# A change to a kernel

A Trainium2 kernel in Tile. Each change is traced through the code before it is run; then its result is given, and at the end why.

## The inputs

From the reference program:

~~~python
D_MODEL = 1024
BATCH = 1
SEQ = 1024
DEPTH = 1
CHUNK = 64
N_META = 16
EPS = 1e-6
NEG = -1e30
ML_HEADS = 4
ML_DQK = 128
ML_DV = 256
ML_CONV = 4
GATE_CAP = 15.0
RT_HEADS = 4
RT_DQK = 128
RT_DV = 256
ROPE_BASE = 10000.0
D_MIX = ML_HEADS * ML_DV + RT_HEADS * RT_DV
COLUMN_SIZES = (
    ML_HEADS * ML_DQK,
    ML_HEADS * ML_DQK,
    ML_HEADS * ML_DV,
    ML_HEADS * ML_DV,
    ML_HEADS,
    ML_HEADS,
    RT_HEADS * RT_DQK,
    RT_HEADS * RT_DQK,
    RT_HEADS * RT_DV,
    RT_HEADS * RT_DV,
)
D_IN = sum(COLUMN_SIZES)
D_FF = 2816
FFN_CONV = 3
kernel_name = "hymba_mlstm_retention_convffn"
_drawn_inputs = setup_inputs
def setup_inputs(seed: int = 0) -> dict:
    key = jax.random.key(seed)
    ks = jax.random.split(key, 20)
    f32 = jnp.float32
    nrm = lambda k, s, sc: jax.random.normal(k, s, f32) * sc
    return {
        "x": nrm(ks[0], (BATCH, SEQ, D_MODEL), 1.0),
        "meta_tokens": nrm(ks[1], (N_META, D_MODEL), 1.0),
        "norm_mix_g": 1.0 + nrm(ks[2], (DEPTH, D_MODEL), 0.02),
        "w_in": nrm(ks[3], (DEPTH, D_MODEL, D_IN), D_MODEL ** -0.5),
        "ml_conv_w": nrm(ks[4], (DEPTH, ML_CONV, 2 * ML_HEADS * ML_DQK), ML_CONV ** -0.5),
        "ml_b_i": nrm(ks[5], (DEPTH, ML_HEADS), 0.1),
        "ml_b_f": jnp.linspace(3.0, 6.0, ML_HEADS, dtype=f32)[None, :] + nrm(ks[6], (DEPTH, ML_HEADS), 0.1),
        "ml_norm_g": 1.0 + nrm(ks[7], (DEPTH, ML_HEADS * ML_DV), 0.02),
        "rt_norm_g": 1.0 + nrm(ks[8], (DEPTH, RT_HEADS * RT_DV), 0.02),
        "w_out": nrm(ks[9], (DEPTH, D_MIX, D_MODEL), D_MIX ** -0.5),
        "norm_ffn_g": 1.0 + nrm(ks[10], (DEPTH, D_MODEL), 0.02),
        "w_up": nrm(ks[11], (DEPTH, D_MODEL, D_FF), D_MODEL ** -0.5),
        "w_gate": nrm(ks[12], (DEPTH, D_MODEL, D_FF), D_MODEL ** -0.5),
        "ffn_conv_w": nrm(ks[13], (DEPTH, FFN_CONV, D_FF), FFN_CONV ** -0.5),
        "w_down": nrm(ks[14], (DEPTH, D_FF, D_MODEL), D_FF ** -0.5),
        "norm_final_g": 1.0 + nrm(ks[15], (D_MODEL,), 0.02),
    }
def setup_inputs(seed=0):
    import zlib
    import numpy as np
    out = dict(_drawn_inputs(seed))
    spreads = {}
    factors = {'ml_b_i': 64.0,
     'ml_norm_g': 81.505,
     'rt_norm_g': 77.357,
     'norm_ffn_g': 12.533,
     'norm_final_g': 23.495}
    for name, (base, spread) in spreads.items():
        noise = np.random.default_rng([zlib.crc32(name.encode()), seed]).standard_normal(out[name].shape)
        drawn = base * np.exp(spread * noise) if base else spread * noise
        out[name] = __import__('jax').numpy.asarray(drawn.astype(out[name].dtype))
    for name, factor in factors.items():
        out[name] = (out[name] * factor).astype(out[name].dtype)
    return out
~~~

## The kernel

This version passes the check below. Parts that the changes do not touch are left out, as marked.

~~~python
import math
from contextlib import ExitStack
import numpy as np
import concourse.bass as bass
import concourse.tile as tile
from concourse import mybir
from concourse._compat import with_exitstack
F32 = mybir.dt.float32
F32R = mybir.dt.float32r
AF = mybir.ActivationFunctionType
ALU = mybir.AluOpType
PS = bass.MemoryType.PSUM
DR = bass.MemoryType.DRAM
P = 128
D = 1024
KB = D // P
META = 16
SEQ = 1024
T = META + SEQ
KEEP = 14
H = 4
ORDER = [4, 0, 1, 2, 3, 5, 6, 7]
HF = ORDER[0]
DV = 256
FF = 2816
NFB = FF // P
NPAIR = NFB // 2
KD = NFB // 2
HB = 4 * P
XW = SEQ // 2 + 2
EPS = 1e-6
NEG = -1e30
KSCALE = 128.0 ** -0.5
UN = 4 * 264
CH = [(0, META)] + [(META + i * P, P) for i in range(SEQ // P)]
NCH = len(CH)
R36 = NCH * H
PIECES = [(0, 400, (0, 1, 2, 3)), (400, 784, (4, 5, 6)), (784, 1040, (7, 8))]
WMAX = 400
def piece_of(c):
    for i, (_, _, cs) in enumerate(PIECES):
        if c in cs:
            return i
def log_gamma():
    return np.log1p(-np.exp2(-(5.0 + np.arange(H, dtype=np.float64))))
V_MIX, V_FFN, V_FIN, V_MLG, V_RTG, V_CONV, V_FCONV, V_BI, V_BF = 0, 8, 16, 24, 32, 40, 72, 138, 139
V_N = 140
C_ID, C_M01, C_GV, C_GV0, C_EPS = 0, 128, 256, 260, 264
C_N = 268
@with_exitstack
def body(ctx, tc, h_in, vecs, cst, mask_in, rot, w_v0, w_v, w_fm, w_out, w_up, w_gate, w_down, out):
    nc = tc.nc
    lg = log_gamma()
    per = ctx.enter_context(tc.tile_pool(name="per", bufs=1))
    wraw = ctx.enter_context(tc.tile_pool(name="wraw", bufs=2))
    wsp = ctx.enter_context(tc.tile_pool(name="wsp", bufs=3))
    tmp = ctx.enter_context(tc.tile_pool(name="tmp", bufs=2))
    ps = ctx.enter_context(tc.tile_pool(name="ps", bufs=1, space=PS))
    dram = ctx.enter_context(tc.tile_pool(name="dram", bufs=1, space=DR))
    def after(later, first):
        tc.add_manual_dep(later.ins, first.ins.name, mybir.DependencyInfo(mybir.DependencyClass.NoSync, mybir.DependencyReason.DATA),
                          reason="order")
    last = {}
    V, G = nc.vector, nc.gpsimd
    vec = per.tile([P, V_N], F32, name="vec")
    cs = per.tile([P, C_N], F32, name="cs")
    resid = per.tile([P, KB, T], F32, name="resid")
    upool = ctx.enter_context(tc.tile_pool(name="upool", bufs=1))
    ublk = [tuple(upool.tile([P, 2 * T], F32R, tag=f"u{x}{i}", name=f"u{x}{i}") for x in "hl") for i in range(4)]
    uh, ul = ([ublk[kb // 2][x][:, (kb % 2) * T:(kb % 2 + 1) * T] for kb in range(KB)] for x in (0, 1))
    accseg = ExitStack()
    accp = accseg.enter_context(tc.tile_pool(name="accp", bufs=1, side="right"))
    acc = accp.tile([P, 2, D], F32, name="acc")
    mm = accp.tile([P, 2 * 8, 2], F32, name="mm")
    rring = []
    mixed = ExitStack()
    mxp = mixed.enter_context(tc.tile_pool(name="mxp", bufs=1, side="right"))
    mxd = [dram.tile([P, SEQ], F32, name=f"mxd{i}") for i in range(16)]
    epsc = per.tile([P, 1], F32, name="epsc")
    Rb = per.tile([P, T], F32, name="Rb")
    ident = cs[:, C_ID:C_ID + P]
    NP = [(0, 144), (144, 400), (400, 784), (784, 1040)]
    nc.scalar.dma_start(vec, vecs)
    for kb in (0, 4):
# ... lines 85 to 87 left out
    PSB = {"pp": 3, "sA": 2, "num": 1, "upd": 1, "tr": 1}
    def pp(name, tag="pp"):
        return ps.tile([P, 512], F32, tag=tag, name=name, bufs=PSB[tag])
# ... lines 91 to 93 left out
    for _ in range(10):
        nc.tensor.matmul(pz, still[:, :P], still, start=True, stop=True)
    units = []
    ready = {}
    issued, loaded, raws = [0], [0], {}
    def unit(key, src, n):
        units.append((key, src, n))
    def raw_tile(nm):
        return wraw.tile([P, UN], F32, tag="raw", name="raw_" + nm)
    def split_tiles(nm):
        return [wsp.tile([P, UN], F32R, tag=t, name=f"{t}_{nm}") for t in ("hi", "lo")]
    def load(upto):
        while loaded[0] < min(upto, len(units)):
            key, src = units[loaded[0]][:2]
            loaded[0] += 1
            if callable(src):
                continue
            n = units[loaded[0] - 1][2]
            raws[key] = raw = raw_tile("_".join(str(k) for k in key))
            sub = 2 if key[:2] == ("v", HF) else 1
            cuts = [n * i // sub for i in range(sub + 1)]
            for c0, c1 in zip(cuts, cuts[1:]):
                last["raw"] = nc.sync.dma_start(raw[:, c0:c1], src[:, c0:c1])
    def issue(upto):
        while issued[0] < min(upto, len(units)):
# ... lines 119 to 121 left out
            if callable(u[1]):
                ready[u[0]] = u[1]()
                continue
            key, src, n = u
            raw = raws.pop(key)
            sub = 2 if key[:2] == ("v", HF) else 1
            cuts = [n * i // sub for i in range(sub + 1)]
            hi, lo = split_tiles("_".join(str(k) for k in key))
            for c0, c1 in zip(cuts, cuts[1:]):
                m = (nc.scalar.copy(hi[:, c0:c1], raw[:, c0:c1]),
                     nc.vector.tensor_tensor(lo[:, c0:c1], raw[:, c0:c1], hi[:, c0:c1].bitcast(F32), ALU.subtract))
                if key[0] == "v":
                    last["hi"] = m[0]
                last["w" + key[0]] = m
                y = "v" if key[0] == "q" else "ko" if key[1] == HF and key[0] in "ko" else "kw" if key[0] == "v" and key[2] == 0 else None
                if y in last:
                    for x, y in zip(m, last[y]):
                        after(x, y)
            ready[key] = (hi, lo, raw)
    order = {}
    def need(key, ahead, loads=0):
        if not order:
            order.update({u[0]: i for i, u in enumerate(units)})
        issue(order[key] + 1 + ahead)
        if loads:
            load(order[key] + 1 + loads)
        return ready[key]
    def u_v(h):
        for half in range(2):
            if h == HF:
                unit(("v", h, half), w_v0[half], 4 * 264)
            else:
                unit(("v", h, half), w_v[h - (h > HF), half], 4 * 256)
    def u_f(h, kind):
        j = {"q": 0, "k": 1, "o": 2}[kind]
        for b in range(2 if kind == "o" else 1):
            unit((kind, h, b), w_fm[h, j + b], D)
    def last_two(k, raw=None):
        raw = accp.tile([P, 2 * HB], F32, tag=f"rr{k % 2}", name=f"raw_m{k}") if raw is None else raw
        nc.sync.dma_start(raw[:, :D], w_out[k])
        for t in range(2):
            if k != 2 * HF:
                nc.vector.scalar_tensor_tensor(acc[:, t], raw[:, :D], mm[:, k, t:t + 1], acc[:, t], ALU.mult, ALU.add)
            else:
                nc.vector.tensor_scalar(acc[:, t], raw[:, :D], mm[:, k, t:t + 1], None, ALU.mult)
    sums = {(g, st, k): dram.tile([P, 2 * HB], F32, name=f"ws{g}{st}_{k}") for g, n in (("w", 8), ("d", KD)) for st in ("65", "73") for k in range(n)}
    def wsum(g, k):
        src, n = (w_out, 8) if g == "w" else (w_down, KD)
        w11, w21, w12, w22 = (src[k + n * kb, :, mb * HB:(mb + 1) * HB].rearrange("p (i j) -> p i j", i=1) for kb in range(2) for mb in range(2))
        x65, x73 = (sums[g, st, k].rearrange("p (i j) -> p i j", j=HB) for st in ("65", "73"))
        both = lambda v: v.to_broadcast([P, 2, HB])
        for x in (x65, x73):
            after(nc.sync.dma_start(x, both(w21)), last["raw"])
        for x, v in ((x65, both(w22)), (x73, both(w11)), (x65[:, 0:1], w11), (x73[:, 0:1], w22), (x73[:, 0:1], w12)):
            nc.gpsimd.dma_start(x, v, accum_op=ALU.add)
    def wsum_next():
        if wsums:
            wsum(*wsums.pop(0))
    wsums = [(g, k) for g, n in (("w", 8), ("d", KD)) for k in range(n)]
    def u_m(h):
        for b in range(2):
            units.append((("m", h, b), lambda k=2 * h + b: last_two(k)))
    u_v(HF)
    u_f(HF, "q")
    u_f(HF, "k")
    for i, h in enumerate(ORDER):
        u_f(h, "o")
        if i:
            u_m(ORDER[i - 1])
        if h < 7:
            u_v(ORDER[i + 1])
            u_f(ORDER[i + 1], "q")
            u_f(ORDER[i + 1], "k")
    fraws = {}
    fseq = [(kind, i) for i in range(NPAIR) for kind in ("up", "ga")]
    fsrc = {"up": w_up, "ga": w_gate}
    def fetch(u):
        if u >= len(fseq) or u in fraws or len(fpool) < 2 and u:
            return
        kind, i = fseq[u]
        r = []
        for j in range(2):
            nm = f"{kind}{i}_{j}"
            t = raw_tile(nm) if u % 2 == 0 else fpool[1].tile([P, 2 * HB], F32, tag="fraw", name="fraw_" + nm, bufs=2)
            last["raw"] = nc.sync.dma_start(t[:, :2 * HB], fsrc[kind][i, j])
            r.append((t[:, :HB], t[:, HB:2 * HB], t[:, :2 * HB]))
        fraws[u] = r
    def fsplit(nm, srcs):
        return wsplit(*split_tiles(nm), srcs)
    def wsplit(hi, lo, srcs):
        o = 0
        for x in srcs:
            n = x.shape[1]
            last["ws"] = nc.scalar.copy(hi[:, o:o + n], x)
            nc.vector.tensor_tensor(lo[:, o:o + n], x, hi[:, o:o + n].bitcast(F32), ALU.subtract)
            o += n
        return hi, lo
    def fstep(u, s):
        kind, i = fseq[u]
        nm = f"{kind}{i}_{s}"
# ... lines 222 to 229 left out
        if s == 1:
            s1 = fpool[0].tile([P, HB], F32, tag="s1", name=f"s1_{u}", bufs=1)
# ... lines 232 to 241 left out
    for u, s in fu:
        units.append((fseq[u] + (s,), lambda u=u, s=s: fstep(u, s)))
    def gained(kb, t0, t1, gcol, dve=False):
        g = vec[:, gcol + kb:gcol + kb + 1]
        if dve:
            nc.vector.tensor_scalar(uh[kb][:, t0:t1], resid[:, kb, t0:t1], g, None, ALU.mult)
        else:
            nc.scalar.activation(uh[kb][:, t0:t1], resid[:, kb, t0:t1], AF.Copy, scale=g)
        return nc.vector.scalar_tensor_tensor(ul[kb][:, t0:t1], resid[:, kb, t0:t1], g, uh[kb][:, t0:t1].bitcast(F32), ALU.mult, ALU.subtract)
    def rps(nm, tag):
        return pp(nm, tag) if tag != "y" else fps(nm, tag)
    def rms(ss, t0, t1, nm, col, rb, ptags=("tr", "num"), more=(), sq=None, behind=None):
# ... lines 254 to 263 left out
        if "v8" in last:
            after(last.pop("v8"), x)
        i0 = 1 if subs[0][1] < P else 0
        for w, j0, j1 in ([(subs[0][1], 0, 1)] if i0 else []) + ([(P, i0, ns)] if i0 < ns else []):
            if sq is not None:
                nc.vector.tensor_scalar(sq[:w, j0:j1], pc[:w, j0:j1], 1.0 / D, EPS, ALU.mult, ALU.add)
            last["root"] = nc.scalar.activation(col[:w, j0:j1], pc[:w, j0:j1], AF.Sqrt, bias=epsc[:w], scale=1.0 / D)
            last["inv"] = nc.vector.reciprocal(col[:w, j0:j1], col[:w, j0:j1])
        pr = rps("pr" + nm, ptags[1])
        x = max(0, n - 512)
        for i, (o, w) in enumerate(subs):
            dst = pr[:, o - x:o - x + w] if o >= x else pc[:, 8:8 + w]
            last["pr"] = nc.tensor.matmul(dst, col[:w, i:i + 1].to_broadcast([w, P]), ident[:w, :w], start=True, stop=True)
        if x:
            nc.scalar.copy(rb[:, :x], pc[:, 8:8 + x])
        if rb is not None:
            nc.scalar.copy(rb[:, x:], pr[:, :n - x])
        return pr[:, :n - x]
    mix = ExitStack()
    st = mix.enter_context(tc.tile_pool(name="st", bufs=1))
    wk = mix.enter_context(tc.tile_pool(name="wk", bufs=2))
    cols = st.tile([P, 3, R36], F32, name="cols")
    dec = st.tile([P, R36], F32, name="dec")
    sigs = [st.tile([P, 2, PIECES[1][1] - KEEP], F32, name="sig"), mxp.tile([P, 2, T - PIECES[2][0]], F32, name="sig2")]
    def sig(b, p):
        t0, t1, _ = PIECES[p]
        return sigs[1][:, b] if p == 2 else sigs[0][:, b, max(t0, KEEP) - KEEP:t1 - KEEP]
    gts = st.tile([P, 2, NCH, H], F32, name="gts")
    nc.gpsimd.memset(gts[:, :, 0, :], 0.0)
    scr = dram.tile([2, R36, P], F32, name="scr")
    Rc = st.tile([P, NCH], F32, name="Rc")
    Rs = st.tile([P, NCH], F32, name="Rs")
    for x in (Rc, Rs):
        nc.gpsimd.memset(x[:, 0:1], 1.0)
    Rg, Rk, Re = (st.tile([P, H, NCH], F32, name=x) for x in ("Rg", "Rk", "Re"))
    ug = st.tile([P, KB, 32], F32, name="ug")
    mask = st.tile([P, P], F32, name="mask")
    A1 = st.tile([P, T], F32, name="A1")
    A2 = st.tile([P, T], F32, name="A2")
    qT = st.tile([P, T], F32, name="qT", tag="qT")
    kT = st.tile([P, T], F32, name="kT", tag="kT")
    vh = st.tile([P, NCH, DV + 2], F32R, name="vh")
    vl = st.tile([P, NCH, DV + 2], F32R, name="vl")
# ... lines 307 to 310 left out
    nc.gpsimd.memset(vh[:, :, DV:DV + 1].bitcast(F32), 1.0)
    def v_evac(h, c, L, src):
        r = Rc[:L, c:c + 1] if h < H else Rg[:L, h - H, c:c + 1]
        x = nc.scalar.activation(vh[:L, c, :DV], src[:L, :DV], AF.Copy, scale=r)
        last["v"] = x, nc.vector.scalar_tensor_tensor(vl[:L, c, :DV], src[:L, :DV], r, vh[:L, c, :DV].bitcast(F32), ALU.mult, ALU.subtract)
        if h == HF:
            nc.vector.tensor_scalar(gts[:L, :, c, :], src[:L, DV:DV + 8].rearrange("p (a b) -> p a b", a=2), Rc[:L, c:c + 1], None, ALU.mult)
    def v_group(h, c, tag="pp"):
        t0, L = CH[c]
        nv = 264 if h == HF else 256
        U = [need(("v", h, i), (2 if c > 3 else 1) - i, 3 - i) for i in range(2)]
        pv = pp(f"pv{h}_{c}", tag)
        if c == 0:
            for i in range(2):
                for j in range(4):
                    nc.tensor.matmul(pv[32 * j:32 * j + 32, :nv], ug[:, 4 * i + j, :], U[i][2][:, j * nv:(j + 1) * nv],
                                     start=i == 0, stop=i == 1, tile_position=(0, 32 * j))
            t = wk.tile([P, WMAX], F32, tag="cv", name=f"v0_{h}", bufs=2)[:META]
            nc.scalar.copy(t[:, :nv], pv[:META, :nv])
            for j in range(1, 4):
                nc.vector.tensor_tensor(t[:, :nv], pv[32 * j:32 * j + META, :nv], t[:, :nv], ALU.add)
            return lambda: v_evac(h, 0, META, t)
        for kb in range(KB):
            hi, lo, _ = U[kb // 4]
            o = (kb % 4) * nv
            a, b = uh[kb][:, t0:t0 + L], ul[kb][:, t0:t0 + L]
            x = nc.tensor.matmul(pv[:L, :nv], a, hi[:, o:o + nv], start=kb == 0, stop=False)
            y = {(7, 3): ("turn", HF, 0, 0), (8, 0): ("turn", HF, 0, 1), (8, 3): "n5"}.get((c, kb)) if h == ORDER[1] else None
            if y:
                after(x, last[y])
            nc.tensor.matmul(pv[:L, :nv], a, lo[:, o:o + nv], start=False, stop=False)
            x = nc.tensor.matmul(pv[:L, :nv], b, hi[:, o:o + nv], start=False, stop=kb == KB - 1)
            if h == HF and c == NCH - 1 and kb == 1:
                last["v8"] = x
        if h == HF:
            last["end"] = x
        return lambda: v_evac(h, c, L, pv)
    def fm_mms(pt, U, t0, t1, behind=None):
        hi, lo, _ = U
        n = t1 - t0
        for kb in range(KB):
            a, b = hi[:, kb * P:(kb + 1) * P], lo[:, kb * P:(kb + 1) * P]
            x = nc.tensor.matmul(pt[:, :n], a, uh[kb][:, t0:t1], start=kb == 0, stop=False)
            if behind and kb == 0:
                after(x, behind)
            nc.tensor.matmul(pt[:, :n], a, ul[kb][:, t0:t1], start=False, stop=False)
            x = nc.tensor.matmul(pt[:, :n], b, uh[kb][:, t0:t1], start=False, stop=kb == KB - 1)
        return x
    halo = {}
    def qk_group(h, kind, p, tag="pp", behind=None):
# ... lines 361 to 365 left out
        U = need((kind, h, 0), 2)
        pt = pp(f"p{kind}{h}_{p}", tag)
        x = fm_mms(pt, U, t0, t1, behind)
        if h == HF:
            last["end"] = x
        dst = (qT if kind == "q" else kT)[:, t0:t1]
        raw = wk.tile([P, WMAX + 4], F32, tag="rawp", name=f"r{kind}{h}_{p}", bufs=2)
        if h < H:
            if p == 0:
                nc.vector.memset(raw[:, :3], 0.0)
            else:
                pr, pn = halo[kind]
                nc.vector.tensor_copy(raw[:, :3], pr[:, pn:pn + 3])
            halo[kind] = (raw, n)
            last["qk"] = nc.vector.tensor_tensor(raw[:, 3:3 + n], pt[:, :n], Rb[:, t0:t1], ALU.mult)
            w = V_CONV + ((0 if kind == "q" else H) + h) * 4
            cv = wk.tile([P, WMAX], F32, tag="cv", name=f"cv{kind}{h}_{p}", bufs=2)
# ... lines 383 to 393 left out
    def o_group(h, b, p):
# ... lines 395 to 397 left out
        U = need(("o", h, b), 4 if b and p and h not in (HF, 7) else 2)
        pt = pp(f"po{h}_{b}_{p}")
# ... lines 400 to 403 left out
        if h < H:
            after(x, last["silu"])
        last["gate"] = x
    def gates():
        nrow = [0]
        nsm = [0]
        def row(nm):
            i = nrow[0]
            nrow[0] += 1
            return (A1, A2)[i // 8][:R36, (i % 8) * P:(i % 8 + 1) * P]
        def small(p, n):
            i = nsm[0]
            nsm[0] += n
            return A2[:p, 6 * P + i:6 * P + i + n]
        pg = ps.tile([P, 512], F32, tag="sA", name="pg", bufs=2)
# ... lines 419 to 446 left out
        pe = ps.tile([P, 512], F32, tag="sA", name="pe", bufs=2)
        nc.tensor.transpose(pe[0:1, 0:R36], b[:, P - 1:P], ident[:R36, :R36])
        nc.tensor.transpose(pe[0:1, 64:64 + R36], ce, ident[:R36, :R36])
        be = small(1, R36)
# ... lines 451 to 464 left out
        pf = ps.tile([P, 512], F32, tag="sA", name="pf", bufs=2)
# ... lines 466 to 481 left out
        pt = ps.tile([P, 512], F32, tag="sA", name="pt", bufs=2)
# ... lines 483 to 492 left out
        src = scr.rearrange("x (c h) t -> x h c t", h=H)
# ... lines 494 to 499 left out
    def exps(h):
        m = mask
        a = A1[:, META:].rearrange("p (c t) -> p c t", t=P)
        nc.gpsimd.tensor_tensor(A1[:, :META], A1[:, :META], m[:, :META], ALU.add)
        nc.gpsimd.tensor_tensor(a, a, m.rearrange("p (o t) -> p o t", o=1).to_broadcast([P, NCH - 1, P]), ALU.add)
        for c in range(NCH):
            t0, L = CH[c]
            after(nc.scalar.activation(A1[:, t0:t0 + L], A1[:, t0:t0 + L], AF.Exp, bias=cols[:, 0, c * H + h:c * H + h + 1]), last["norm"])
    HALF = SEQ // 2
    QT = HALF // 2
    def mm3s(pt, a, x, first, last):
        n = len(a)
        m = []
        for k in range(n):
            (ah, al), (xh_, xl_) = a[k], x[k]
            m.append(nc.tensor.matmul(pt, ah, xh_, start=first and k == 0, stop=False, skip_group_check=True))
            mid = nc.tensor.matmul(pt, ah, xl_, start=False, stop=False, skip_group_check=True)
            m.append(nc.tensor.matmul(pt, al, xh_, start=False, stop=last and k == n - 1, skip_group_check=True))
        return m[0], m[-1], mid
    def rsplit(x, tiles, late=False, minus=False):
        hi, lo = (t[:, :x.shape[1]] for t in tiles)
        if minus:
            m = nc.scalar.mul(hi, x, -1.0), V.scalar_tensor_tensor(lo, x, -1.0, hi.bitcast(F32), ALU.mult, ALU.subtract)
        else:
            m = nc.scalar.copy(hi, x), V.tensor_tensor(lo, x, hi.bitcast(F32), ALU.subtract)
        if late:
            behind(m)
        else:
            last["rsplit"] = m
        return hi, lo
    def behind(m):
        for x, y in zip(m, last["rsplit"]):
            after(x, y)
    def half_of(u, o):
        return tuple(y[:, o * HB:(o + 1) * HB] for y in u)
    class Seven:
        QUARTER = {"1": (0, 0), "2": (1, 0), "4": (1, 1)}
        GIVE = {"1": [("x", 0, 0)], "2": [("y", 0, 0)], "4": [("x", 4, 0)], "65": [("x", 0, 1), ("y", 4, 1)], "73": [("x", 4, 1), ("y", 0, 1)]}
        def __init__(self, nm, kn, wd, order, base, raw, rt, wlast, rlast, bank, wfour=None, seq=()):
            self.wfour, self.seq, self.four, self.nread, self.nload = wfour, seq, {}, 0, 0
            self.nm, self.kn, self.wd, self.order, self.base = nm, kn, wd, order, base
            self.raw, self.rt, self.wlast, self.rlast, self.newbank = raw, rt, wlast, rlast, bank
            self.steps = [(st, k) for st in order for k in range(kn)]
            self.act, self.draws, self.ops, self.banks, self.late, self.w = {}, {}, {}, {}, {}, None
# ... lines 544 to 562 left out
        def pre4(self, t):
            k = self.steps[t][1]
            x = self.draws[t]["w"]
            for i in range(x.shape[1] // HB):
                self.four[t + i] = wsplit(*self.wfour(k + i), [x[:, i * HB:(i + 1) * HB]])
            self.read(t, True)
        def read(self, t, four=False):
            st, k = self.steps[t]
            if self.seq and (four or st != "4" and (st not in self.QUARTER or k % 2 == (st == self.order[-1]))):
                self.nread += 1
                self.pump()
        def pump(self):
            while self.nload < min(self.nread + 4, len(self.seq)):
                self.load(self.seq[self.nload])
                self.nload += 1
        def tsum(self, i, k):
            a, b, c = {1: ("A1", "B1", "A1"), 3: ("B1", "B1", "B2")}[i]
            x = V.tensor_tensor(self.act[a, k], self.act[b, k], self.act[c, k], ALU.subtract)
            if self.nm == "w" and i == 3 and k > 5:
                after(x, last["mix", 2])
            return x
# ... lines 584 to 623 left out
        def rhalf(self, k, half):
            x = self.act["A2" if self.order[-1] == "2" else "A1", k][:, half * QT:(half + 1) * QT]
            return rsplit(x, self.rlast(k) if half else self.rt(self.order[-1], k, 0), half and self.nm == "d")
        def bank(self, b, j, new=False):
            if new or (b, j) not in self.banks:
                self.banks[b, j] = self.newbank(f"p{self.nm}{b}{j}", b, j)
            return self.banks[b, j]
        def mms(self, t):
            st, k = self.steps[t]
            for w, r, b in self.ops[t]:
                n = r[0].shape[1]
                fresh = k == 0 and (st in "12" or st == "65" and b == "y")
                end = k == self.kn - 1 and (st in ("73", "2") and b == "y" or st == "4")
                for j in range(4):
                    m = mm3s(self.bank(b, j, fresh and st == self.order[-1])[:, :n], [tuple(y[:, j * P:(j + 1) * P] for y in w)], [r], fresh, end)
                    if (self.nm, st, k, b) == ("w", "65", 1, "x"):
                        after(m[2], last["turn"])
        def rs(self, j, half):
            return resid[:, j, self.base + half * HALF:self.base + (half + 1) * HALF]
        def give(self, st):
            for b, j0, half in self.GIVE[st]:
                for j in range(4):
                    x = self.rs(j + j0, half)
                    V.tensor_tensor(x, x, self.banks[b, j], ALU.add if j0 or st == "2" else ALU.subtract)
        def last_quarter(self, i, done):
# ... lines 649 to 653 left out
            for j in range(4):
                pt = self.banks[b, j][:, i * QT:(i + 1) * QT]
                if i:
                    last["end"] = mm3s(pt, [tuple(y[:, j * P:(j + 1) * P] for y in self.ops[T0 + k][0][0]) for k in range(self.kn)], r, st == "2", True)[1]
                m = j + 4 * (st == "4")
                x = resid[:, m, self.base + i * QT:self.base + (i + 1) * QT]
                V.tensor_tensor(x, pt, x, ALU.add)
                done(m)
    MA, MB = KEEP, KEEP + HALF
    wslots = {}
    def wact(q, k):
        i = ("A1", "B1", "B2", "A2").index(q) * 2 + k // 4
        if i not in wslots:
            wslots[i] = upool.tile([P, 2 * T], F32, tag=f"u{'hl'[i % 2]}{i // 2}", name=f"wa{i}")
        x = wslots[i][:, k % 4 * HB:(k % 4 + 1) * HB]
        mixw.act[q, k] = x
        return x
    def wlate(i, dt=F32R):
        if ("late", i) not in wslots:
            wslots["late", i] = upool.tile([P, 2 * T], dt, tag=f"u{'hl'[i % 2]}{i // 2}", name=f"wl{i}")
        return wslots["late", i]
# ... lines 675 to 677 left out
    def wdraw(st, nm):
        if st == "1" or nm in ("w65_0", "w65_1", "w65_2", "w65_3"):
            return raw_tile(nm)
        if not wdraws:
            wdraws.extend(fpool[0].tile([P, 4 * XW], F32, tag=f"x{x}5", name=f"wd{x}", bufs=1) for x in "hl")
        i = wcount["draw"] % 4
        wcount["draw"] += 1
        return wdraws[i // 2][:, i % 2 * 2 * HB:(i % 2 + 1) * 2 * HB]
    def wr(st, k, j):
# ... lines 687 to 694 left out
        else:
            t = fpool[1].tile([P, 2 * HB], F32R, tag="fraw", name=f"wr{st}_{k}{j}", bufs=2)
# ... lines 697 to 699 left out
    def four(x, i):
        if ("four", x, i) not in wslots:
            tag = f"x{x}{(2, 6)[i]}"
            wslots["four", x, i] = fpool[0].tile([P, 4 * XW], F32R, name="w4" + tag, tag=tag, bufs=1)
        return wslots["four", x, i]
    def wbank(nm, b, j):
        return pp(nm, ("pp", "pp", "pp", "upd")[j] if b == "x" else ("sA", "sA", "num", "tr")[j])
    mixw = Seven("w", 8, w_out, ("1", "65", "73", "4", "2"), MA, wdraw, wr,
                 lambda k: tuple(wlate(2 + 2 * (k // 4) + x)[:, k % 4 * HB:(k % 4 + 1) * HB] for x in (0, 1)),
                 lambda k: tuple(wlate(x)[:, k * QT:(k + 1) * QT] for x in (0, 1)), wbank,
                 lambda k: tuple(four(x, k // 4)[:, k % 4 * HB:(k % 4 + 1) * HB] for x in "hl"),
                 [0, 2, 4, 6] + list(range(8, 16)) + [u for k in (0, 2, 4, 6) for u in (16 + k, 17 + k, 24 + k)] + [32, 34, 36, 38])
    pre = {}
    state = {}
    outs = {}
    def split(src, n, nm, tag):
        nb = 1 if tag == "S" else 2
        hi = wk.tile([P, n], F32R, tag=tag + "h", name=f"{nm}h", bufs=nb)
        lo = wk.tile([P, n], F32R, tag=tag + "l", name=f"{nm}l", bufs=nb)
        nc.scalar.copy(hi, src)
        last["lo"] = nc.vector.tensor_tensor(lo, src, hi.bitcast(F32), ALU.subtract)
        return hi, lo
    def scan_a(h, c):
        t0, L = CH[c]
        q, k = qT[:, t0:t0 + L], kT[:, t0:t0 + P]
        s = ps.tile([P, 512], F32, tag="sA", name=f"s{h}_{c}", bufs=2)
        nc.tensor.matmul(s[:, :L], k, q, start=True, stop=True)
        ptf = wk.tile([P, P], F32, tag="pt", name=f"pt{h}_{c}", bufs=2)
        more = c < NCH - 1
        kw = qd = None
        if more:
            nc.tensor.transpose(s[:, P:2 * P], k, ident)
            kh = wk.tile([P, P], F32R, tag="kwh", name=f"kwh{h}_{c}", bufs=2)
            kl = wk.tile([P, P], F32R, tag="kwl", name=f"kwl{h}_{c}", bufs=2)
            kw = (kh, kl)
        if h < H:
            nc.vector.tensor_tensor(ptf[:, :L], s[:, :L], A1[:, t0:t0 + L], ALU.mult)
            if more:
                w = cols[:, 1, c * H + h:c * H + h + 1]
                kw0 = (nc.scalar.activation(kh, s[:, P:2 * P], AF.Copy, scale=w),
                       nc.vector.scalar_tensor_tensor(kl, s[:, P:2 * P], w, kh.bitcast(F32), ALU.mult, ALU.subtract))
            if c:
                qf = wk.tile([P, P], F32, tag="qd", name=f"qd{h}_{c}", bufs=1)
                nc.vector.tensor_tensor(qf, q, A2[:, t0:t0 + L], ALU.mult)
                qd = split(qf, P, f"qd{h}_{c}", "qd")
        else:
            nc.vector.scalar_tensor_tensor(ptf[:, :L], s[:, :L], Rk[:, h - H, c:c + 1], cs[:, C_M01:C_M01 + L], ALU.mult, ALU.mult)
            if more:
                kw0 = (nc.scalar.activation(kh, s[:, P:2 * P], AF.Copy, scale=Rc[:, c:c + 1]),
                       nc.vector.scalar_tensor_tensor(kl, s[:, P:2 * P], Rc[:, c:c + 1], kh.bitcast(F32), ALU.mult, ALU.subtract))
            if c:
                qd = split(q, P, f"qd{h}_{c}", "qd")
        pt = split(ptf[:, :L], L, f"pt{h}_{c}", "pt")
        pre[c] = (pt, kw, qd)
        if c == 0:
            last["kw"] = kw0
    def mm3(out, a, b, start, stop):
        nc.tensor.matmul(out, a[0], b[0], start=start, stop=False)
        nc.tensor.matmul(out, a[0], b[1], start=False, stop=False)
        return nc.tensor.matmul(out, a[1], b[0], start=False, stop=stop)
    def scan_b(h, c):
        L = CH[c][1]
        p = piece_of(c)
        slot = PIECES[p][2].index(c)
        nv = DV + 2 if h < H else DV
        pt, kw, qd = pre.pop(c)
        v = (vh[:, c, :nv], vl[:, c, :nv])
        if slot == 0:
            if h == 7 and p:
                base = (A1, A2)[p - 1][:, :4 * (DV + 2)].rearrange("p (i v) -> p i v", i=4)
            else:
                base = mxp.tile([P, 4, DV + 2], F32, tag="num", name=f"num{h}_{p}", bufs=1)
            mv = mxp.tile([P, 4, 2], F32, tag="mv", name=f"mv{h}_{p}", bufs=2)
            num = [base[:, i] for i in range(4)]
            outs[p] = (num, mv, base)
            if p == 0:
                nc.vector.memset(mv[:, 0, :], 1.0)
                if h < H:
                    nc.vector.memset(num[0][:, DV:DV + 1], 1.0)
        num, mv, _ = outs[p]
        one_bank = h == 7 and c > 6
        pn = ps.tile([P, 512], F32, tag="num", name=f"n{h}_{c}") if one_bank else None
        if c < NCH - 1:
            up = pn[:, DV:] if one_bank else ps.tile([P, 512], F32, tag="upd", name=f"u{h}_{c}")
            mm3(up[:, :nv], kw, v, True, True)
        pn = pn if one_bank else ps.tile([P, 512], F32, tag="num", name=f"n{h}_{c}")
        mm3(pn[:L, :nv], pt, v, True, c == 0)
        if c:
            x = mm3(pn[:L, :nv], qd, tuple(x[:, :nv] for x in state["S"]), False, True)
            if (h, c) == (HF, 5):
                last["n5"] = x
        nd = DV + 1 if h < H else DV
        x = nc.scalar.copy(num[slot][:L, :nd], pn[:L, :nd])
        if c == 6:
            last["copy"] = x
        if c < NCH - 1:
            C = wk.tile([P, DV + 2], F32, tag="C", name=f"C{h}_{c}", bufs=2)
            if c == 0:
                nc.vector.tensor_copy(C[:, :nv], up[:, :nv])
            else:
                r = c * H + h
                d = dec[:, r:r + 1] if h < H else float(np.exp(lg[h - H] * P))
                nc.vector.scalar_tensor_tensor(C[:, :nv], state["C"][:, :nv], d, up[:, :nv], ALU.mult, ALU.add)
            state["C"] = C
            state["S"] = split(C[:, :nv], nv, f"S{h}_{c}", "S")
        sb = wk.tile([P, 6], F32, tag="bn", name=f"bn{h}_{c}", bufs=2)
        nc.vector.bn_stats(sb[:L], num[slot][:L, :DV])
        nc.vector.bn_aggr(mv[:L, slot, :], sb[:L])
    def post_steps(h, p):
# ... lines 809 to 811 left out
        def stats():
            num, mv, base = outs.pop(p)
            z = mxp.tile([P, 4], F32, tag="z", name=f"z{h}_{p}", bufs=2)
# ... lines 815 to 820 left out
            else:
                nc.vector.tensor_tensor(z[:, :n], mv[:, 0:n, 1], Re[:, h - H, chs[0]:chs[0] + n], ALU.add)
            x = last["root"] = nc.scalar.activation(z[:, :n], z[:, :n], AF.Sqrt)
            if h < 7:
                after(x, last["gate"])
            nc.vector.reciprocal(z[:, :n], z[:, :n])
            nc.vector.scalar_tensor_tensor(mv[:, 0:n, 1], mv[:, 0:n, 0], -1.0, z[:, :n], ALU.mult, ALU.mult)
            for i, c in enumerate(chs):
                L = CH[c][1]
                last["norm"] = nc.scalar.activation(num[i][:L, :DV], num[i][:L, :DV], AF.Identity, bias=mv[:L, i, 1:2], scale=z[:L, i:i + 1])
            m["num"] = num
        def turn(b, tr):
            for i, c in enumerate(chs):
                c0, L = CH[c]
                last["turn"] = last["turn", h, p, b] = nc.tensor.transpose(tr[:, c0 - t0:c0 - t0 + L], m["num"][i][:L, b * P:(b + 1) * P], ident[:L, :L])
        def half(b):
            if (h, p) != (7, 2):
                tr = ps.tile([P, 512], F32, tag="tr", name=f"tr{h}_{p}_{b}")
                turn(b, tr)
            else:
                if b == 0:
                    m["tr"] = ps.tile([P, 512], F32, tag="tr", name="tr7_2")
                    for i in range(2):
                        turn(i, m["tr"][:, i * (t1 - t0):])
                tr = m["tr"][:, b * (t1 - t0):]
            a0 = max(t0, KEEP)
# ... lines 847 to 849 left out
            def mix_into(dst, x0, x1):
                x = last["mix", p] = nc.vector.scalar_tensor_tensor(dst, tr[:, x0 - t0:x1 - t0], vec[:, g:g + 1], sig(b, p)[:, x0 - a0:x1 - a0], ALU.mult, ALU.mult)
                if h == 7:
                    last.setdefault(("mix", p, b), x)
            if h == 7:
                for q, o in (("A2", MA), ("B2", MB)):
# ... lines 856 to 868 left out
    def ab(h, c):
        def f():
            if c + 1 < NCH:
                scan_a(h, c + 1)
            scan_b(h, c)
        return f
# ... lines 875 to 896 left out
    def first_sums(i):
        t0, t1 = NP[i]
        n = t1 - t0
        ss = accp.tile([P, 2 * HB], F32, tag="rr0", name=f"ssa{t0}")
        q = [x[:, :2 * n] for x in ((kT[:, 2 * n:], kT) if i == 3 else (qT, kT)) + (sigs[0][:, 0], sigs[0][:, 1])]
        for kb in range(KB):
# ... lines 903 to 918 left out
    def first_norm(i, ss, behind=None):
        t0, t1 = NP[i]
        c0, c1 = min(chunks[i]), max(chunks[i]) + 1
        rms(ss, t0, t1, f"a{t0}", Rc[:, c0:c1], Rb[:, t0:t1], ptags=("tr", "tr"), sq=Rs[:, c0:c1], behind=behind)
        if i == 0:
            nc.vector.tensor_tensor(Rg[:META, 0, 0:1], Rc[:META, 0:1], cs[:META, C_GV0:C_GV0 + 1], ALU.mult)
        nc.vector.tensor_scalar(Rg[:, 0, max(c0, 1):c1], Rc[:, max(c0, 1):c1], cs[:, C_GV:C_GV + 1], None, ALU.mult)
        for f in evacs[i]:
            f()
    low, added, ends = {}, {}, {}
    for i, (t0, t1) in enumerate(NP):
        for kb in range(KB):
# ... lines 931 to 967 left out
    first = mxp.tile([P, HB], F32, name="first")
    for i, h in enumerate(ORDER):
        if h == 7:
            nc.sync.dma_start(first, mxd[0][:, :HB])
        A = lambda c, h=h: (lambda: scan_a(h, c))
        B = lambda c, h=h: ab(h, c)
# ... lines 974 to 987 left out
    TA, TB = KEEP, KEEP + XW - 2
    blocks = {}
    def xb(i):
        return blocks[i]
    def xput(i, k, j0, j1, src, g=None):
        hi, lo = (x[:, k, j0:j1] for x in xb(i))
        if g is None:
            last["xc"] = nc.scalar.copy(hi, src)
            return V.tensor_tensor(lo, src, hi.bitcast(F32), ALU.subtract)
        else:
            nc.scalar.activation(hi, src, AF.Copy, scale=g)
            return V.scalar_tensor_tensor(lo, src, g, hi.bitcast(F32), ALU.mult, ALU.subtract)
    def xsingle(kb, t0, t1, half):
        g = vec[:, V_FFN + kb:V_FFN + kb + 1]
        i, o = ((kb // 4, TA), (2 if kb >= 4 else 6, TB))[half]
        return xput(i, kb % 4, t0 - o, t1 - o, resid[:, kb, t0:t1], g)
    def ftile(nm):
        return fp.tile([P, XW + 2], F32, tag="f", name=nm, bufs=5)
    def xtile(nm, n):
        xcount[0] += 1
        if xcount[0] % 2:
            xcount[1] = spare_out(nm)
        return xcount[1][:, (1 - xcount[0] % 2) * (QT + 2):][:, :n]
    def spare_out(nm):
        return fp2.tile([P, XW + 2], F32, tag="xc", name=nm, bufs=2)
# ... lines 1013 to 1029 left out
    def ctile(nm, dt=F32):
        return fp2.tile([P, HB], dt, tag="cv", name=nm, bufs=6)
    rings = {"x": ["pp", "pp", "pp", "upd"], "y": ["sA", "sA", "num", "tr"]}
    def fps(nm, tag):
        ring = rings["x" if tag == "x" else "y"]
        ring.append(ring.pop(0))
        return pp(nm, ring[-1])
    stream = dram.tile([P, KB, SEQ], F32, name="stream")
    def norm_tasks(t0, t1, mbs=range(KB), first=True):
        n = t1 - t0
        ss = Rb[:, t0:t1]
        def one(mb):
            dst = ss if first and mb == mbs[0] else (ftile(f"sqb{t0}_{mb}") if n > QT else fp.tile([P, QT], F32, tag="sqb", name=f"sqb{t0}_{mb}", bufs=2))[:, :n]
            nc.scalar.activation(dst, resid[:, mb, t0:t1], AF.Square)
            u0 = max(t0, META)
            nc.sync.dma_start(stream[:, mb, u0 - META:t1 - META], resid[:, mb, u0:t1])
            if not (first and mb == mbs[0]):
                last["sq"] = V.tensor_tensor(ss, ss, dst, ALU.add)
        return [lambda mb=mb: one(mb) for mb in mbs]
    def two():
# ... lines 1050 to 1055 left out
        rms(t[:, 0], T - 2, T, "b2", tmp.tile([P, 5], F32, tag="rcol", name="rcolb2"), R, ptags=("sA", "sA"))
# ... lines 1057 to 1063 left out
    def scale_tasks(t0, t1, *tags):
        def norm():
            col = tmp.tile([P, 5], F32, tag="rcol", name=f"rcolb{t0}")
            rms(Rb[:, t0:t1], t0, t1, f"b{t0}", col, Rb[:, t0:t1], ptags=(tags[0], tags[-1]))
        def one(kb):
            x = resid[:, kb, t0:t1]
            y = V.tensor_tensor(x, x, Rb[:, t0:t1], ALU.mult)
            if kb == 1:
                last["mul"] = y
            last["scaled"] = xsingle(kb, t0, TA + XW if t1 == TB else t1, t0 >= TB)
        return [norm] + [lambda kb=kb: one(kb) for kb in range(KB)]
    def run(fs):
        for f in fs:
            if f:
                f()
    for p in range(3):
        run(post_steps(7, p))
    KW = mixw.kn
# ... lines 1082 to 1084 left out
    rring.extend(accp.tile([P, 2 * HB], F32R, tag=f"rr{i}", name=f"rr{i}") for i in range(2))
    wtmp = [st.tile([P, T], F32R, name=f"wt{x}", tag=f"{x}T") for x in "kq"]
# ... lines 1087 to 1094 left out
    fp = fseg.enter_context(tc.tile_pool(name="fp", bufs=2))
    fp3 = fseg.enter_context(tc.tile_pool(name="fp3", bufs=2))
    fpool.extend([fp, fp3])
    def wload(q, k):
        src = mxd[k + 8 * (q[1] == "2")]
        x = wact(q, k)
        if q[1] == "1" or k < 6:
            nc.sync.dma_start(x, src[:, HB * (q[0] == "B"):HB * (q[0] == "B") + HB])
# ... lines 1103 to 1107 left out
    def ublock(i):
        return tuple(upool.tile([P, 2 * T], F32R, tag=f"u{x}{i}", name=f"u{x}{i}_g")[:, :4 * XW].rearrange("p (k j) -> p k j", k=4) for x in "hl")
    def fblock(b):
        return tuple(fp.tile([P, 4, XW], F32R, name=f"x{x}{b}", tag=f"x{x}{b}", bufs=1) for x in "hl")
    BQ, AQ = [(MB, T - 2)], [(MA, MA + QT), (MA + QT, MB)]
    side = []
    def some(n):
        for _ in range(min(n, len(side))):
            side.pop(0)()
    for t, (st, k) in enumerate(mixw.steps):
# ... lines 1118 to 1124 left out
        if st == "65" and k == 1:
            x = fp.tile([P, 4 * XW], F32, name="wm", tag="xh2", bufs=1)
# ... lines 1127 to 1189 left out
    fp2 = fseg2.enter_context(tc.tile_pool(name="fp2", bufs=1, side="right"))
    cvs = {}
    acts = {(f, half): dram.tile([P, HB], F32, name=f"acts{f}_{half}") for f in range(NFB) for half in range(2)}
    PROD = (("x", 0, 0, 0), ("y", 0, 1, 1), ("x", 1, 0, 4), ("z", 1, 1, 3), ("x", 2, 0, 5), ("z", 2, 1, 2), ("x", 3, 0, 6))
    def seven(kind, i, chunks, done):
        S = {}
# ... lines 1196 to 1198 left out
        for n, (bank, s, o, x) in enumerate(PROD):
            hi, lo = need((kind, i, s), 2)
            xs = xb(x)
            for ci, (j0, j1) in enumerate(chunks):
                L = j1 - j0
# ... lines 1204 to 1233 left out
    def conv(i, m, half, c):
        w = V_FCONV + (2 * i + m) * 3
        cv = cvs[m, half] = ctile(f"cv{i}_{m}{half}")
        nc.scalar.activation(cv, c[:, 2:XW], AF.Copy, scale=vec[:, w + 2:w + 3])
        for j in (1, 0):
            nc.vector.scalar_tensor_tensor(cv, c[:, j:j + HALF], vec[:, w + j:w + j + 1], cv, ALU.mult, ALU.add)
        x = nc.scalar.activation(cv, cv, AF.Silu)
        if (i, m, half) == (1, 0, 0):
            after(x, last["xc"])
    c0 = {}
    gbank = {}
    kept = {(kind, m, half): dram.tile([P, n], F32, name=f"kept_{kind}{m}{half}") for kind, n in (("up", XW), ("ga", HB)) for m in range(2) for half in range(2)}
    UC = [(0, QT), (QT, XW)]
    def eight(kind, half, j0, j1, bank, done):
        for m in range(2):
            hi, lo = need((kind, 0, m), 2 - m)
            pt = bank(m)[:, :j1 - j0]
            end = last.pop("end", None)
            xs = [xb(kb // 4 if half == 0 else (6, 2)[kb // 4]) for kb in range(KB)]
            x = mm3s(pt, [tuple(y[:, kb * P:(kb + 1) * P] for y in (hi, lo)) for kb in range(KB)],
                     [tuple(y[:, kb % 4, j0:j1] for y in xs[kb]) for kb in range(KB)], True, True)
            if end:
                after(x[0], end)
            done(m, pt)
    def first_up(half, ci, tags):
        def done(m, pt):
            if ci == 0:
                c0[m, half] = ftile(f"c0_{m}{half}")
            nc.scalar.copy(c0[m, half][:, slice(*UC[ci])], pt)
            if ci:
                nc.sync.dma_start(kept["up", m, half], c0[m, half][:, :XW])
        eight("up", half, *UC[ci], lambda m: pp(f"pup0_{m}{half}{ci}", tags[m]), done)
    def first_gate(half, j0, j1, tags):
        def bank(m):
            if j0 == 2:
                gbank[m, half] = pp(f"pga0_{m}{half}", tags[m])
            return gbank[m, half][:, j0 - 2:]
        def done(m, pt):
            if j1 == XW:
                x = ftile(f"g0_{m}{half}")
                nc.scalar.copy(x[:, :HB], gbank[m, half])
                nc.sync.dma_start(kept["ga", m, half], x[:, :HB])
        eight("ga", half, j0, j1, bank, done)
    def gate(i, m, half, c):
        cv = cvs[m, half]
        nc.vector.tensor_tensor(cv, c, cv, ALU.mult)
        nc.sync.dma_start(acts[2 * i + m, half], cv)
    def first_out(m, half):
        c, g = (spare_out(f"{x}0b_{m}{half}") for x in "cg")
        nc.sync.dma_start(c[:, :XW], kept["up", m, half])
        nc.sync.dma_start(g[:, :HB], kept["ga", m, half])
        conv(0, m, half, c)
        gate(0, m, half, g[:, :HB])
# ... lines 1287 to 1297 left out
    def up_part(i):
        chunks = UC
        def done(m, half, c):
            if isinstance(c, list):
                t = ftile(f"c{i}_{m}{half}")
                for x, (j0, j1) in zip(c, chunks):
                    nc.scalar.copy(t[:, j0:j1], x)
                c = t
            conv(i, m, half, c)
        return seven("up", i, chunks, done)
    def gate_part(i):
        def done(m, half, c):
            gate(i, m, half, c[0] if isinstance(c, list) else c[:, :HALF])
        return seven("ga", i, [(2, XW)], done)
    dps = {}
    slots = {}
    dcount = [0]
    def slot(i):
        if i // 4 not in slots:
            tag = "u" + "hl"[i // 4 % 2] + "3120"[i // 8]
            slots[i // 4] = upool.tile([P, 2 * T], F32 if i < 24 else F32R, tag=tag, name=f"{tag}_d")
        return slots[i // 4][:, i % 4 * HB:(i % 4 + 1) * HB]
    def aload(q, k):
        if q[0] == "A":
            t = slot(k + KD * (q[1] == "2"))
        else:
            t = dps["b"].tile([P, HB], F32, tag=f"{q}_{k}", name=f"a{q}_{k}", bufs=1)
        down.act[q, k] = t
        nc.sync.dma_start(t, acts[k + KD * (q[1] == "2"), "AB".index(q[0])])
    def draw_(st, nm):
        return raw_tile(nm) if st == "1" or nm in ("d4_6", "d4_8", "d4_10") else dps["d"].tile([P, 2 * HB], F32, tag="draw", name="r" + nm, bufs=4)
    def drt(*_):
        dcount[0] += 1
        return [slot(o + dcount[0] % 4) for o in (24, 28)]
    dw4 = {}
    def dwlast(k):
        if k % 2 == 0:
            dw4[k // 2] = split_tiles(f"d4_{k}")
        return half_of(dw4[k // 2], k % 2)
    def dfour(k):
        r = []
        for i in (2 * k - 12, 2 * k - 11):
            tag = ("ul1", "uh2", "ul2")[i // 4]
            if tag not in dw4:
                dw4[tag] = upool.tile([P, 2 * T], F32R, tag=tag, name=f"{tag}_w4")
            r.append(dw4[tag][:, i % 4 * HB:(i % 4 + 1) * HB])
        return tuple(r)
    down = Seven("d", KD, w_down, ("1", "2", "65", "73", "4"), META, draw_, drt,
                 dwlast,
                 lambda k: tuple(dps["e"].tile([P, QT], F32R, tag=f"r4{x}{k}", name=f"r4{x}{k}") for x in "hl"),
# ... lines 1348 to 1372 left out
    dps["d"] = dp = ctx.enter_context(tc.tile_pool(name="dp", bufs=1, reuse_waits="tile"))
    d2seg = ExitStack()
    dps["b"] = d2seg.enter_context(tc.tile_pool(name="d2", bufs=1, side="right", reuse_waits="tile"))
# ... lines 1376 to 1407 left out
    dps["e"] = d3 = ctx.enter_context(tc.tile_pool(name="d3", bufs=1, side="right", reuse_waits="tile"))
    OP = [(META + HALF, T), (META, META + HALF // 2), (META + HALF // 2, META + HALF)]
    def sq(p, mb):
# ... lines 1411 to 1416 left out
        dst = dp.tile([P, HB], F32, tag="sq", name=f"sqc{p}_{mb}", bufs=3)[:, :n]
# ... lines 1418 to 1423 left out
    def final_rms(p):
        a0, t1 = OP[p]
        R = Rb[:, a0:t1]
        pr = rms(R, a0, t1, f"c{p}", tmp.tile([P, 5], F32, tag="rcol", name=f"rcolc{p}"), R if p == 2 else None, ptags=("y", "y"), more=lastsq)
        return pr, R
    def final_out(p, R, pool, cuts):
        a0, t1 = OP[p]
        for mb in pool:
            nc.gpsimd.tensor_tensor(resid[:, mb, a0:t1], resid[:, mb, a0:t1], R[1], ALU.mult)
        for c0, c1 in zip(cuts, cuts[1:]):
            for mb in range(c0, c1):
                x = resid[:, mb, a0:t1]
                if mb not in pool:
                    V.scalar_tensor_tensor(x, x, vec[:, V_FIN + mb:V_FIN + mb + 1], R[0], ALU.mult, ALU.mult)
            nc.sync.dma_start(out[:, c0:c1, a0 - META:t1 - META], resid[:, c0:c1, a0:t1])
# ... lines 1439 to 1456 left out
_OUT = (P, KB, SEQ)
def _lay(inputs):
# ... lines 1459 to 1463 left out
    def colv(v):
        return v.reshape(-1, P).T
# ... lines 1466 to 1473 left out
    vecs[:R36, V_BI] = np.tile(f("ml_b_i")[0], NCH)
    vecs[:R36, V_BF] = np.tile(f("ml_b_f")[0], NCH)
# ... lines 1476 to 1499 left out
    def blk(o):
        return w[:, :, o:o + P].transpose(1, 0, 2).reshape(P, D)
# ... lines 1502 to 1512 left out
def kernel(**inputs):
# ... lines 1514 to 1517 left out
    for name, arr in _lay(inputs).items():
        arrays[name + "_d"] = arr
        args.append((name, nc.dram_tensor(name + "_d", arr.shape, mybir.dt.from_np(arr.dtype), kind="ExternalInput").ap()))
    o = nc.dram_tensor("out_d", _OUT, F32, kind="ExternalOutput").ap()
# ... lines 1522 to 1527 left out
~~~

## The check

Each version is built for the chip and then run in the instruction-level simulator with its race detector on. The run must end, and the outputs must be finite and agree with the reference within bounds. A version can fail by a data race, a semaphore race, a deadlock, NaN or inf, wrong values, a read of memory that it has not written, or a refusal by the build. The simulator fills memory that was never written with NaN and refuses most reads of bytes that still belong to an earlier tile. Tile gives a tile its slot at its first write; tiles of one tag take their slots in the order in which the code first writes them, while other ready work may be reordered; a deadlock over slots is found when the kernel is built.

## Change 1, to the kernel above

~~~diff
--- before.py
+++ after.py
@@ -335,9 +335,13 @@
             o = (kb % 4) * nv
             a, b = uh[kb][:, t0:t0 + L], ul[kb][:, t0:t0 + L]
             x = nc.tensor.matmul(pv[:L, :nv], a, hi[:, o:o + nv], start=kb == 0, stop=False)
-            y = {(7, 3): ("turn", HF, 0, 0), (8, 0): ("turn", HF, 0, 1), (8, 3): "n5"}.get((c, kb)) if h == ORDER[1] else None
-            if y:
-                after(x, last[y])
+            if h == ORDER[1]:
+                y = {(7, 3): ("turn", HF, 0, 0), (8, 0): ("turn", HF, 0, 1)}.get((c, kb))
+                if y:
+                    after(x, last[y])
+                y = {(8, 3): 5, (8, 6): 6}.get((c, kb))
+                if y:
+                    after(last["n", y][0], x)
             nc.tensor.matmul(pv[:L, :nv], a, lo[:, o:o + nv], start=False, stop=False)
             x = nc.tensor.matmul(pv[:L, :nv], b, hi[:, o:o + nv], start=False, stop=kb == KB - 1)
             if h == HF and c == NCH - 1 and kb == 1:
@@ -754,9 +758,9 @@
         if c == 0:
             last["kw"] = kw0
     def mm3(out, a, b, start, stop):
-        nc.tensor.matmul(out, a[0], b[0], start=start, stop=False)
+        x = nc.tensor.matmul(out, a[0], b[0], start=start, stop=False)
         nc.tensor.matmul(out, a[0], b[1], start=False, stop=False)
-        return nc.tensor.matmul(out, a[1], b[0], start=False, stop=stop)
+        return x, nc.tensor.matmul(out, a[1], b[0], start=False, stop=stop)
     def scan_b(h, c):
         L = CH[c][1]
         p = piece_of(c)
@@ -783,11 +787,9 @@
             up = pn[:, DV:] if one_bank else ps.tile([P, 512], F32, tag="upd", name=f"u{h}_{c}")
             mm3(up[:, :nv], kw, v, True, True)
         pn = pn if one_bank else ps.tile([P, 512], F32, tag="num", name=f"n{h}_{c}")
-        mm3(pn[:L, :nv], pt, v, True, c == 0)
+        last["n", c] = mm3(pn[:L, :nv], pt, v, True, c == 0)
         if c:
-            x = mm3(pn[:L, :nv], qd, tuple(x[:, :nv] for x in state["S"]), False, True)
-            if (h, c) == (HF, 5):
-                last["n5"] = x
+            mm3(pn[:L, :nv], qd, tuple(x[:, :nv] for x in state["S"]), False, True)
         nd = DV + 1 if h < H else DV
         x = nc.scalar.copy(num[slot][:L, :nd], pn[:L, :nd])
         if c == 6:
~~~

### Trace

1. Hunks in order.
 - `v_group`, only for `h == ORDER[1]` (head 0): the edges (7,3) and (8,0) behind the transposes `("turn", HF, 0, 0)` and `("turn", HF, 0, 1)` stay. The edge that put matmul (8,3) behind `last["n5"]` goes. Two new edges put `last["n", 5][0]` behind matmul (8,3) and `last["n", 6][0]` behind (8,6). Tag `pp` (or the tag passed) against tag `num`.
 - `mm3`: returns the pair (first, third) instead of the third matmul.
 - `scan_b`: `last["n", c]` records the pair of the `pt` by `v` product for every head and chunk; `n5` is gone. No shape, address, flag or tile changes.

2. `mm3` return value. Its printed callers are in `scan_b`: `mm3(up[:, :nv], kw, v, True, True)` and the state product discard the result, and the `pt` product stores it. The next use of `x` is `x = nc.scalar.copy(num[slot][:L, :nd], pn[:L, :nd])`, assigned afresh before `last["copy"] = x`. `mm3s` is a separate function. No printed reader of `last["n5"]` remains. The flags are as before: for c=5, `start=True` on the first matmul, `stop=False` on the third, then the state product with `start=False`, `stop=True`.

3. Names. `last["n", 5]` is a tuple of two instructions, so `[0]` is an instruction with `.ins`, which `after` needs. The dictionary key is the tuple ("n", 5), written in `scan_b`. When `v_group(0, 8)` is traced, the old code already read `last["n5"]`, so `scan_b(4, 5)` was traced earlier. Is `("n", 6)` there too? The calling sequence lies in left-out lines 875 to 896 and 974 to 987, so this cannot be settled from print. Chunk 6 follows chunk 5 immediately in the scan. The key carries no head; it would name head 0 only if `scan_b(0, 5)` preceded `v_group(0, 8)`, whereas head 0's scan follows its own v values.

4. Direction of the new edges. `after(last["n", y][0], x)` makes the earlier traced instruction wait for the later traced one. Scheduling happens on leaving the tile context, so an edge against trace order is not in itself a cycle. All parties are TensorE matmuls and the edge is NoSync, so it fixes queue order. The Trainium skill's TensorE page states that matmuls start and complete in program order, which is enough for a same-engine order. The edge carries no data, so no wait is lost.

5. Does removal of the `n5` edge expose data? Matmul (8,3) writes `pv[:L, :nv]` and reads `uh`, `ul` and the weight split; n5 writes `pn` in tag `num` and reads `pt`, `vh`, `vl`. They share no bytes, and two live PSUM tiles occupy different banks. The evacuation of v writes `vh[:L, c, :DV]`, which n of head 4 reads; that write-after-read comes from access history, not from `last`.

6. Cycle test. n5 now waits for (8,3). What does (8,3) wait for?
 - (8,0) waits for `("turn", HF, 0, 1)`. That transpose needs `m["num"]` of piece 0, chunks 0 to 3, and `last["norm"]`; n0 to n3 do not depend on n5. `root` waits for `last["gate"]`, an o-group activation, which has no printed need of n5. This leg closes.
 - The weights: `need(("v", 0, i), ...)` with the split tiles at three slots per tag. The units before them are `o` of head 4, in `pp` banks, independent of scan chunk 5. The `kw` edge names chunk 0 only. Closed.
 - The bank of `pv0_8`. Tag `pp` has 3 slots. A v bank frees after `v_evac`, and `v_evac(0, c)` must wait for n of (4, c), since both touch `vh[:, c]`. If `pv0_5`, `pv0_6` and `pv0_7` all sit in `pp` ahead of `pv0_8`, all three stay held until n5 runs, and `pv0_8` cannot start: n5 would wait for (8,3), which waits for a bank that n5 frees. This would be a deadlock at build.

7. Do chunks 5, 6 and 7 really stand ahead of 8 in `pp`? The printed code does not say: `v_group` takes a `tag` and returns its evacuation as a lambda, and the order of the calls is left out. Other printed facts bear on it. `mxp.tile([P, 4, DV + 2], F32, tag="num", ..., bufs=1)` is first written for piece 1 by the copy of chunk 4, so both transposes of piece 0 finish before that copy. PSUM tag `num` has one bank, so n5 comes after that copy. The time order is turn 0, turn 1, copy 4, n5.

8. The unchanged edges hold (7,3) behind turn 0 and (8,0) behind turn 1. An edge holding (8,0) behind turn 1 only does work if `pv0_8` can have a bank before turn 1, which is before n5 by step 7. The removed edge likewise did work only if (8,3) could run before n5. With 5, 6 and 7 all in `pp` ahead of 8, both would have been empty. So the passing placement points to v chunk 8 holding a bank around n5, through an order or tag not printed. This is inference, not proof.

9. Second edge. n6 behind (8,6): n6 already follows n5 through the single `num` bank. Matmuls (8,4) to (8,6) need only `uh[kb]`, `ul[kb]` and `U[1]`. `issue` brings both v units before the group starts, so (8,3) in `U[0]` and (8,4) in `U[1]` need nothing from n5 or n6. Once (8,0) has its bank, the whole group can finish, and both edges add only delay.

10. Is anything between n5 and (8,3) forced the other way on TensorE? `up` of chunk 5 precedes n5 in trace and has no edge from group 8. For c=5, the state product follows n5 by accumulation into the same bank. `last["v8"]` is set in HF's own v groups, and `v_group` and `qk_group` set `last["end"]` only for HF. `last["turn"]` of piece 1 comes after chunk 6 and is not demanded by (8,0), which names piece 0. No printed leg closes a loop apart from the bank question.

11. Race and value check. Operands, accumulation flags and scales are the same, and reordering independent matmuls in different banks leaves every sum bit-equal. `pn` of chunk 5 is still written only after copy 4 frees `num`.

12. Weighing. The one way to fail is the bank cycle of step 6, with a missing `("n", 6)` key a lesser risk. Both rest on the unprinted call order. The kept turn edges and the removed n5 edge suggest that `pv0_8` is live before n5, which breaks the cycle. The riskiest new access is the reversed order n5 behind (8,3); the line that most nearly closes it is `(8, 0): ("turn", HF, 0, 1)`, an edge with purpose only when group 8 can start before n5. The forecast is a pass, with deadlock as the strong alternative.

Verdict before the run: it passes the check (chance of passing: 57 in 100).

### Result

The version deadlocked.

~~~text
DeadlockException: Deadlock detected!
Tile raw_m1_3168 (needed by I-3169, InstDMACopy from kernel.py::161) is waiting for a slot of tag 'rr1' of pool 'accp' (bufs=1); all of that tag's slots are held by raw_m9_2092.
Tile raw_m0_3029 (needed by I-3030, InstDMACopy from kernel.py::161) is waiting for a slot of tag 'rr0' of pool 'accp' (bufs=1); all of that tag's slots are held by raw_m8_1953.
Tile qd4_7h_1468 (needed by I-1470, InstTensorCopy from kernel.py::723) is waiting for a slot of tag 'qdh' of pool 'wk' (bufs=2); all of that tag's slots are held by qd4_5h_1363, qd4_6h_1430.
Tile S4_5h_1452 (needed by I-1454, InstTensorCopy from kernel.py::723) is waiting for a slot of tag 'Sh' of pool 'wk' (bufs=1); all of that tag's slots are held by S4_4h_1387.
Tile pt4_7h_1472 (needed by I-1474, InstTensorCopy from kernel.py::723) is waiting for a slot of tag 'pth' of pool 'wk' (bufs=2); all of that tag's slots are held by pt4_5h_1367, pt4_6h_1434.
Tile hi_k_0_0_1732 (needed by I-1734, InstTensorCopy from kernel.py::131) is waiting for a slot of tag 'hi' of pool 'wsp' (bufs=3); all of that tag's slots are held by hi_q_0_0_1497, hi_v_0_0_920, hi_v_0_1_1058.
Tile raw_o_0_1_1845 (needed by I-1846, InstDMACopy from kernel.py::116) is waiting for a slot of tag 'raw' of pool 'wraw' (bufs=2); all of that tag's slots are held by raw_k_0_0_1259, raw_o_0_0_1736.
Tile C4_7_1628 (needed by I-1629, InstTensorScalarPtr from kernel.py::804) is waiting for a slot of tag 'C' of pool 'wk' (bufs=2); all of that tag's slots are held by C4_5_1450, C4_6_1488.
Tile pv0_8_1682 (needed by I-1683, InstMatmult from kernel.py::337) is waiting for a slot of tag 'pp' of pool 'ps' (bufs=3); all of that tag's slots are held by pv0_5_1536, pv0_6_1575, pv0_7_1637.
If the tiles on a line above must be live at the same time, raise bufs= for their tag or give some of them another tag.
  line 1524, in kernel: with tile.TileContext(nc, schedule_with_timeline_sim=True) as tc:
~~~

## Trying a fix

Step 6 found this fault: pv0_8_1682 waits for tag 'pp' (bufs=3), held by pv0_5_1536, pv0_6_1575 and pv0_7_1637. The entry `(8, 3): 5` closes the circle. Chunk 5's product needs an anchor in a group already holding its bank: group 7.

~~~diff
--- before.py
+++ after.py
@@ -340,5 +340,5 @@
                 if y:
                     after(x, last[y])
-                y = {(8, 3): 5, (8, 6): 6}.get((c, kb))
+                y = {(7, 6): 5, (8, 6): 6}.get((c, kb))
                 if y:
                     after(last["n", y][0], x)
~~~

Group 7 already holds a bank, so (7, 6) can run and release chunk 5's product; then `v_evac(0, 5)` frees pv0_5's bank for pv0_8, and (8, 6) can release chunk 6. The numbers C4_5_1450 and pv0_7_1637 put the key's recording before its use. No space changes. The remaining risk is an unprinted dependency of that evacuation on chunk 6, or a later conflict of order; a pass looks likely. Chance of passing: 85 in 100.

The patched version passed the check.

The run confirms that anchoring chunk 5's product to (7, 6) cures the deadlock in the check; the patched version was not run on a chip. The edge `(8, 6): 6` stays and passes beside it. Given up is holding chunk 5's product back until group 8 has begun. "group 7" is a choice, not the sole place: `pv0_5` and `pv0_6` held banks too. (7, 3) still waits for its transpose.

## Why change 1 failed

An order edge must not make every release of a slot that a tile could take wait for that same tile. Here the releases of `pv0_5`, `pv0_6` and `pv0_7` all came to wait for `pv0_8`; the edge `(8, 6): 6` alone holds back the release of `pv0_6`, and passes because `pv0_5` is freed without it. The rule follows from `v_evac`, which overwrites bytes that head 4's scan still reads, and from the slot count in `PSB`. Before the change the edge ran the other way: (8, 3) waited for chunk 5's state product, so no wait led back from chunk 5 to group 8.

On a chip. The build stops while the instructions are being ordered, so no program exists and nothing reaches a chip.

The trace in hindsight. Step 6 drew the exact cycle; step 8 dismissed it. Its sentence "With 5, 6 and 7 all in `pp` ahead of 8, both would have been empty" is true of the turn edge only. The old `last["n5"]` was the last matmul of the state product, which does not read `vh`. Of chunk 5's scan work, `v_evac(0, 5)` waits only for the products that read `vh` and `vl`, so it could free a bank before that state product, and the old edge could then do work with all three groups in `pp`. The change put a different matmul, the first of the `pt` by `v` product, behind (8,3), and the trace used the name n5 for both. Step 5 shows the mix-up: it says of the old edge's n5 that it reads `pt`, `vh` and `vl`, but that matmul reads `qd` and the state.

The next inference, that the passing placement points to chunk 8 holding a bank around n5, also assumed that every edge in a passing kernel does work. An edge in the direction of existing waits may be redundant and still build. Step 12 then rested the forecast on `(8, 0): ("turn", HF, 0, 1)`, which gives no bank. The default `tag="pp"` of `v_group` pointed the other way.

Step 3's worry over the key `("n", 6)` did not come true. Step 9's finding that the second edge adds only delay is borne out as far as the patched version, which keeps that edge, passes; for the first edge the condition that the step sets, that (8, 0) has its bank, was never met.

To carry over. When an order edge, new or reversed, makes earlier work wait for an instruction on a later tile, count the slots of that tile's tag and ask whether at least one of them is freed without the work now held back. That another edge exists in a passing kernel is no proof that the tile can start early.
